# A change to a kernel

A Trainium2 kernel in raw Bass. Each change is traced through the code before it is run; then its result is given, and at the end why.

## The inputs

From the reference program:

~~~python
D_MODEL = 1024
BATCH = 1
SEQ = 256
DEPTH = 4
DEC_BATCH = 8
DEC_SEQ = 1
PAST_LEN = 1024
PAGE_SIZE = 128
N_MIXERS = 3
N_LAYERS_NSA = (DEPTH + 2) // 3
N_LAYERS_HGRN = (DEPTH + 1) // 3
N_LAYERS_SSD = DEPTH // 3
ADA_CHUNKS = 6
NORM_EPS = 1e-6
D_FF = 4 * D_MODEL
NSA_HEADS = 16
NSA_HEAD_DIM = D_MODEL // NSA_HEADS
NSA_KV_HEADS = 4
NSA_GROUP = NSA_HEADS // NSA_KV_HEADS
CMP_STRIDE = 16
CMP_LEN = 2 * CMP_STRIDE
CMP_HIDDEN = 2 * NSA_HEAD_DIM
SEL_BLOCK = 64
SEL_TOP_N = 16
WINDOW = 512
WIN_Q_BLOCK = 128
SEL_Q_BLOCK = 16
NSA_Q_W = NSA_HEADS * NSA_HEAD_DIM
NSA_KV_W = NSA_KV_HEADS * NSA_HEAD_DIM
NSA_IN_W = NSA_Q_W + 6 * NSA_KV_W + 3 * NSA_HEADS
REL_BUCKETS = 32
REL_MAX_DIST = 128
HG_EXPAND = 128
HG_HEADS = D_MODEL // HG_EXPAND
HG_DK = HG_EXPAND
HG_DV = D_MODEL // HG_HEADS
HG_CHUNK = 64
HG_IN_W = 2 * HG_HEADS * HG_DK + 2 * HG_HEADS * HG_DV
SSD_D_INNER = 2 * D_MODEL
SSD_HEAD_DIM = 64
SSD_HEADS = SSD_D_INNER // SSD_HEAD_DIM
SSD_GROUPS = 8
~~~

The reference program's inputs, by name, type and shape:

~~~text
x_prompt: float32 [1, 256, 1024]
x_sample: float32 [8, 1, 1024]
cache_nsa_kv: float32 [2, 80, 128, 4, 4, 64]
cache_nsa_win: float32 [2, 8, 512, 2, 4, 64]
state_hgrn: float32 [1, 8, 8, 128, 128]
state_ssd: float32 [1, 8, 32, 64, 128]
state_ssd_conv: float32 [1, 8, 3, 4096]
page_table: int32 [8, 8]
c_prompt: float32 [1, 1024]
c_sample: float32 [8, 1024]
rel_bias: float32 [32, 16]
hgrn_lower_bounds: float32 [4, 1024]
w_ada: float32 [4, 1024, 6144]
b_ada: float32 [4, 6144]
norm_gains: float32 [4, 4, 1024]
w_mlp_in: float32 [4, 1024, 4096]
w_mlp_out: float32 [4, 4096, 1024]
nsa_w_in: float32 [2, 1024, 2608]
nsa_cmp_pos: float32 [2, 2, 32, 64]
nsa_cmp_w1: float32 [2, 2, 2048, 128]
nsa_cmp_w2: float32 [2, 2, 128, 64]
nsa_w_out: float32 [2, 1024, 1024]
hg_w_in: float32 [1, 1024, 4096]
hg_norm: float32 [1, 128]
hg_w_out: float32 [1, 1024, 1024]
ssd_w_in: float32 [1, 1024, 6176]
ssd_conv_w: float32 [1, 4, 4096]
ssd_conv_b: float32 [1, 4096]
ssd_dt_bias: float32 [1, 32]
ssd_a_log: float32 [1, 32]
ssd_d: float32 [1, 32]
ssd_norm: float32 [1, 2048]
ssd_w_out: float32 [1, 2048, 1024]
~~~

## The kernel

This version passes the check below. Parts that the changes do not touch are left out, as marked.

~~~python
import math
from contextlib import ExitStack
import numpy as np
import concourse.bass as bass
from concourse import mybir
F32 = mybir.dt.float32
I32 = mybir.dt.int32
ALU = mybir.AluOpType
ACT = mybir.ActivationFunctionType
AX = mybir.AxisListType
D = 1024
DT = D // 128
SEQ = 256
NB = 8
T = SEQ + NB
# ... lines 16 to 25 left out
HEADS = 16
KV = 4
HD = 64
GRP = HEADS // KV
CMP = 16
# ... lines 31 to 43 left out
ZT = SSD_I // 128
# ... lines 45 to 57 left out
def _constants():
    p = np.arange(128)
    wide, at = [], {}
    def put(name, a):
        a = np.asarray(a, np.float32).reshape(128, -1)
        at[name] = (sum(x.shape[1] for x in wide), a.shape[1])
# ... lines 64 to 76 left out
    put("group_sum", s // GRP == t // GRP)
# ... lines 78 to 97 left out
        self.sem, self.base, self.given = sem, 0, 0
    def at(self, k):
        return self.base + k
    def on(self, instruction, by=1, times=1):
# ... lines 102 to 111 left out
def bc(ap, axis, n):
    ap = ap.unsqueeze(axis)
    shape = list(ap.shape)
    shape[axis] = n
    return ap.broadcast_to(shape)
def hybrid_trunk(nc, a, outs, consts, stop=None):
    (y_p, y_s, kv_p, kv_s, win_p, win_s, hg_p, hg_s, ssd_p, ssd_s, conv_p, conv_s) = outs
    ctx = ExitStack()
    with ctx:
# ... lines 121 to 144 left out
        PS = ctx.enter_context(nc.psum_tensor("PS", [128, 8, 512], F32))
        def con(name, rows=128):
            o, n = WIDE_AT[name]
            return wide[0:rows, o:o + n]
        ident = con("ident")
        class Place:
            def __init__(self, start=0):
                self.at = start
            def __call__(self, *shape, rows=128):
                n = int(np.prod(shape))
                v = arena[0:rows, self.at:self.at + n]
# ... lines 156 to 179 left out
        stored = signal("stored")
# ... lines 181 to 275 left out
        def stage_prepare():
            P = Place()
            xtok = P(3, D)
            ctok = P(D, rows=C)
            rows = P(6, 128)
            nar = arena[0:32, P.at:P.at + NARROW.shape[1]]
            P.at += NARROW.shape[1]
            relb = P(HEADS, rows=32)
            bd = P(512, rows=HEADS)
# ... lines 285 to 300 left out
            with nc.Block() as block:
                @block.sync
                def _(sp):
                    for dst, src in [(wide[:, :], consts[0]), (nar, consts[1]),
# ... lines 305 to 308 left out
                        loaded.on(sp.dma_start(dst, src), 16)
                    for src, i, r, n in tables:
                        loaded.on(sp.dma_start(rows[r:r + n, i, :], src), 16)
# ... lines 312 to 322 left out
                    stored.on(sp.dma_start(bias_dram[:, 0:nb], mats.rearrange("p a b c -> p (a b c)")), 16)
                    stored.on(sp.dma_start(bias_dram[:, nb:], bcmp.rearrange("p a b c -> p (a b c)")), 16)
                    sp.wait_ge(stored.sem, stored.at(32))
                @block.vector
                def _(v):
# ... lines 328 to 344 left out
                    for i in range(2):
                        src = PS[:, 5, i * 240:(i + 1) * 240].rearrange("p (n h) -> p h n", h=HEADS)
                        step(nc.vector.tensor_tensor(bcmp[:, i], src, bc(cadd[:, i], 1, HEADS), ALU.add))
                    for n in range(8):
                        v.wait_ge(aux_ready.sem, aux_ready.at(3 + n))
                        src = PS[:, 4 + n % 4, :].rearrange("p (h t) -> p h t", h=4)
                        dst = mats[:, n // 4, 4 * (n % 4):4 * (n % 4) + 4, :]
                        if n < 4:
                            ins = nc.vector.tensor_tensor(dst, src, bc(con("causal_add"), 1, 4), ALU.add)
                        else:
                            ins = nc.vector.tensor_copy(dst, src)
# ... lines 356 to 363 left out
                    step(nc.vector.tensor_tensor(lbe, lbs, bc(lbt[:, 0], 1, DEPTH), ALU.subtract))
# ... lines 365 to 371 left out
                    step(nc.vector.tensor_tensor(lbe, lbe, bc(lbt[:, 1], 1, DEPTH), ALU.mult))
# ... lines 373 to 385 left out
                def _(pe):
                    pe.wait_ge(loaded.sem, loaded.at(16 * 19))
                    for n, (i, r, o) in enumerate(spans):
                        if n >= 4:
                            pe.wait_ge(mm_taken.sem, mm_taken.at(n - 3))
                        mm_ready.on(nc.tensor.transpose(PS[:, n % 4, 0:r], rows[0:r, i, :], ident[0:r, 0:r]))
# ... lines 392 to 430 left out
        def ada_bias(l, bank, i, first, turn):
            dst = mod[:, l % 2, bass.ds(i * turn + first, 4), :]
            bias = par[:, bass.ds(i * turn + (128 + l * 48 + first), 4)]
            src = PS[:, bank, 0:128].rearrange("p (m c) -> p m c", c=32)[:, :, 0:C]
            return nc.vector.tensor_tensor(dst, src, bc(bias, 2, C), ALU.add)
# ... lines 436 to 464 left out
        def take_m(s, t, ps):
            s.m_squared.on(nc.scalar.activation(sq[:, t, :], ps, ACT.Square))
            s.m_moved.on(nc.scalar.activation(mT[:, t, :], ps, ACT.Copy))
# ... lines 468 to 485 left out
        def post_dve(v, s, l, which, moved=None):
# ... lines 487 to 489 left out
            step(nc.vector.tensor_tensor(coef_post[:, :, :], md[:, part * DT:(part + 1) * DT, :],
                                         bc(gain(l, which), 2, C), ALU.mult))
# ... lines 492 to 496 left out
            def scale(p):
                m = mT[:, 2 * p:2 * p + 2, :]
                dve_step.on(nc.vector.tensor_tensor(m, m, bc(rstd[:, :], 1, 2), ALU.mult))
# ... lines 500 to 507 left out
        def pre_dve(v, s, l, which, after_post, early=None):
# ... lines 509 to 513 left out
            step(nc.vector.tensor_tensor(coef_pre[:, :, :], coef_pre[:, :, :], bc(gain(l, which), 2, C), ALU.mult))
# ... lines 515 to 521 left out
            def scale(p):
                s.x_scaled.on(nc.vector.tensor_tensor(hT[:, 2 * p:2 * p + 2, 0:SEQ], xT[:, 2 * p:2 * p + 2, 0:SEQ],
                                                      bc(rstd[:, 0:SEQ], 1, 2), ALU.mult))
            scale(0)
            step(nc.vector.tensor_tensor(samples, samples, bc(rstd[:, SEQ:T], 1, DT), ALU.mult))
# ... lines 527 to 554 left out
        def mlp_parts(l, h, s):
# ... lines 556 to 567 left out
            left, right = slice(0, HALF), slice(HALF, T)
# ... lines 569 to 690 left out
            def act_part(act):
                step = stepper(act, act_step)
                for n in range(8):
# ... lines 694 to 696 left out
                    mlp_copied.on(nc.scalar.activation(m1, both(0), ACT.Copy))
# ... lines 698 to 702 left out
                for i in range(2):
                    n = 11 + 4 * i
                    act.wait_ge(mlp_product.sem, product_done(n, 1))
                    mlp_copied.on(nc.scalar.activation(n1, both(0), ACT.Copy))
                    for tiles, columns, done in ((slice(2, 4), slice(0, T), 6), (slice(0, 2), left, 7), (slice(0, 2), right, 8)):
                        act.wait_ge(mlp_sums.sem, mlp_sums.at(56 + 8 * i + done))
                        t = slice(4 * i + tiles.start, 4 * i + tiles.stop)
# ... lines 710 to 730 left out
            def dve_part(v):
# ... lines 732 to 746 left out
                def add(dst, x, y):
                    mlp_sums.on(nc.vector.tensor_tensor(dst, x, y, ALU.add))
# ... lines 749 to 825 left out
        def output_parts(s):
# ... lines 827 to 846 left out
            def sp_part(sp):
                sp.wait_ge(mm_taken.sem, mm_taken.at(6))
                stored.on(sp.dma_start(y_p[0].rearrange("(i p) n -> p i n", p=128), ytok[:, 0:2, :]), 16)
                stored.on(sp.dma_start(y_s[:, 0, :], ytok[0:NB, 2, :]), 16)
                sp.wait_ge(stored.sem, stored.at(32))
# ... lines 852 to 885 left out
        def page_numbers(sp, at, engine=mybir.EngineType.SP):
# ... lines 887 to 893 left out
        def pages(sp, L, items, engine=mybir.EngineType.SP):
            for n in range(0, len(items), 4):
                numbers = page_numbers(sp, [b * PAGES + j for b, j, r, dst, sig in items[n:n + 4]], engine)
                for number, (b, j, r, dst, sig) in zip(numbers, items[n:n + 4]):
                    page = cache_pages[bass.ds(number + L * N_PHYS, 1), :, r, :].rearrange("g t n -> (g t) n")
                    sig.on(sp.dma_start(dst, page), 16)
# ... lines 900 to 910 left out
        def nsa_places():
# ... lines 912 to 916 left out
            p["qpad"] = P(NB, 2, 32)
            p["vnew"] = P(2 * KV * HD, rows=NB)
            p["pos"] = P(2)
            p["sample_end"] = P.at
            p["qT"] = P(2, GRP, T)
            p["kT_sel"] = P(2, T)
            p["kT_win"] = P(2, T)
            p["kc_p"] = P(2, N_CMP_P)
# ... lines 925 to 930 stand in the diff
                ins = nc.tensor.matmul(PS[32 * x:32 * x + NB, bank, 0:128], hT[:, k, SEQ:T],
                                       w[:, k, x * 128:(x + 1) * 128], start=k == 0, stop=k == 7)
            return ins
        cmp_weighted = signal("cmp_weighted")
        pos_terms = [rstd[:, 128 * r:128 * r + 128] for r in range(2)]
        def nsa_in_parts(l, h):
            L = l // 3
            p = nsa_places()
# ... lines 939 to 944 left out
            kv = p["kv"]
            def sp_part(sp):
# ... lines 947 to 957 left out
                stored.on(sp.dma_start(kv_p[L, 0].rearrange("(i p) r k d -> p i (r k d)", p=128),
                                       kv[:, 0:2, 0:1024]), 16)
                stored.on(sp.dma_start(kv_s[L, :, 0].rearrange("b r k d -> b (r k d)"), kv[0:NB, 2, 0:1024]), 16)
                stored.on(sp.dma_start(win_p[L, 0].rearrange("(i p) r k d -> p i (r k d)", p=128),
                                       kv[:, 0:2, 1024:1536]), 16)
                stored.on(sp.dma_start(win_s[L, :, WIN - 1].rearrange("b r k d -> b (r k d)"),
                                       kv[0:NB, 2, 1024:1536]), 16)
            def pe_part(pe):
# ... lines 966 to 992 left out
                for j, c0 in enumerate((512, 640, 1024, 1152)):
                    b = j % 4
                    for m in range(3):
                        r = 128 if m < 2 else NB
                        ins = nc.tensor.transpose(PS[:, b, m * 128:m * 128 + r], kv[0:r, m, c0:c0 + 128],
                                                  ident[0:r, 0:r])
                    pt_ready.on(ins)
            def act_part(act):
                for n in range(np_):
                    act.wait_ge(plan[n][0].sem, plan[n][1])
                    if n < 8:
                        half = 64 * (n // 2 % 2)
                        for e in range(2):
                            ins = nc.scalar.activation(p["qT"][half:half + 64, n // 4, 2 * (n % 2) + e, :],
                                                       PS[64 * e:64 * e + 64, n % 4, 0:T], ACT.Copy,
                                                       scale=HD ** -0.5)
                    else:
                        u, m = divmod(n - 8, 3)
                        if m < 2:
                            ins = nc.scalar.activation(kv[:, m, u * UC:(u + 1) * UC], PS[:, n % 4, :], ACT.Copy)
                        else:
                            for x in range(4):
                                ins = nc.scalar.activation(kv[0:NB, 2, u * UC + 128 * x:u * UC + 128 * x + 128],
                                                           PS[32 * x:32 * x + NB, n % 4, 0:128], ACT.Copy)
# ... lines 1017 to 1021 left out
            def dve_part(v):
# ... lines 1023 to 1027 left out
                    weight_position(v, mT_flat[:, 0:2048].rearrange("p (j e) -> p j e", j=16), L, 0, j, cmp_weighted.at(j))
                v.wait_ge(in_taken.sem, in_taken.at(8))
                for par2 in range(2):
                    for at in range(2):
                        for h in range(2):
                            rows = slice(64 * h, 64 * h + 64)
                            dst = p["qpad"][rows, par2::2, at, par2 * 16 + 8 * at + 4 * h:par2 * 16 + 8 * at + 4 * h + 4]
                            src = p["qT"][rows, at, :, SEQ + par2:T:2].rearrange("p g b -> p b g")
# ... lines 1036 to 1043 stand in the diff
            st["used"] += 5
            return sp_part, pe_part, act_part, dve_part
        bias_near, bias_far = signal("bias_near"), signal("bias_far")
        nb = 2 * HEADS * 128
        bias_mats = bias_dram[:, 0:nb].rearrange("p (i h n) -> p i h n", i=2, h=HEADS)
        bias_cmp = bias_dram[:, nb:].rearrange("p (i h n) -> p i h n", i=2, h=HEADS)
        def prompt_bias(p):
            kv = p["kv"]
            near = kv[:, 0:2, 0:GRP * 128].rearrange("p i (g n) -> p i g n", g=GRP)
            bcmp = kv[:, 2, 0:2 * HEADS * N_CMP_P].rearrange("p (i h n) -> p i h n", i=2, h=HEADS)
# ... lines 1054 to 1062 left out
        def stage_nsa_compress(l):
# ... lines 1064 to 1072 left out
            rows = lambda g: 128 if g < 4 else SEQ // CMP
            fc = [0, 256, 256, 512, 288]
            def compressed(act, n):
# ... lines 1076 to 1078 left out
                if r == 0:
                    src = PS[:, b, 0:256].rearrange("p (a n) -> p a n", a=2)
                    if g < 4:
                        ins = nc.scalar.activation(
                            p["kc_s"][:, :, 2 * g:2 * g + 2, 0:N_CMP_S],
                            src[:, :, 0:126].rearrange("p a (b n) -> p a b n", b=2), ACT.Copy)
                    else:
                        ins = nc.scalar.activation(p["kc_p"], src[:, :, 0:N_CMP_P], ACT.Copy)
                elif g < 4:
                    ins = nc.scalar.activation(p["vc_s"][0:63, 2 * g:2 * g + 2, :],
                                               PS[0:63, b, :].rearrange("p (b n) -> p b n", b=2), ACT.Copy)
                else:
                    ins = nc.scalar.activation(p["vc_p"][0:N_CMP_P, :], PS[0:N_CMP_P, b, 0:256], ACT.Copy)
                out_taken.on(ins)
            def regroup(i, h, t):
                n, x = divmod(i, 8)
                jj, b = divmod(x, 2)
                R = rows(order[n][0])
                src = PS[64 * h:64 * h + 64, 4 + i % 4, t * 256:(t + 1) * 256]
                if R == 128:
                    src = src.rearrange("p (a c u q) -> p u a q c", a=2, c=8, u=2)
                    for u in range(2):
                        dst = xt[64 * t:64 * t + 64, jj + 4 * u, :].rearrange("p (a k b q c) -> p a k b q c", a=2, k=2,
                                                                               b=2, c=8)
                        yield dst[:, :, h, b], src[:, u]
                else:
                    dst = xt[64 * t:64 * t + 64, jj + 4 * b, :].rearrange("p (a k n) -> p a k n", a=2, k=2)[:, :, h]
                    yield dst[:, :, 0:R], src.rearrange("p (a n) -> p a n", a=2)[:, :, 0:R]
            with nc.Block() as block:
                @block.sync
                def _(sp):
                    loaded.on(sp.dma_start(w1[1], a["nsa_cmp_w1"][L, 1].rearrange("(j p) e -> p j e", p=128)), 16)
                    chunk_pages(sp, L, 1, G)
                    sp.wait_ge(stored.sem, stored.at(0))
                    near, bcmp = prompt_bias(p)
                    bias_near.on(sp.dma_start(near, bias_mats[:, :, 0:GRP, :]), 16)
# ... lines 1115 to 1127 left out
                def _(pe):
# ... lines 1129 to 1131 left out
                    def turn(n, j):
                        i = 8 * n + j
                        g, r = order[n]
                        R = rows(g)
# ... lines 1136 to 1203 left out
                def _(v):
# ... lines 1205 to 1208 left out
                    for i in range(8 * len(order)):
                        v.wait_ge(pt_ready.sem, pt_ready.at(i + 1))
                        for t in range(2):
                            for dst, src in regroup(i, 0, t):
                                ins = nc.vector.tensor_copy(dst, src)
# ... lines 1214 to 1221 left out
                @block.scalar
                def _(act):
                    def regroups(i0, i1):
                        for i in range(i0, min(i1, 8 * len(order))):
                            act.wait_ge(pt_ready.sem, pt_ready.at(i + 1))
                            for t in range(2):
                                for dst, src in regroup(i, 1, t):
# ... lines 1229 to 1238 stand in the diff
                            act.wait_ge(aux_taken.sem, aux_taken.at(n + 1))
                        act.wait_ge(mm_ready.sem, mm_ready.at(n + 1))
                        given.on(nc.scalar.activation(hid[:, 0:m], PS[:, n % 2, 0:m], ACT.Gelu_apprx_tanh,
                                                      bias=p["pos"][:, r:r + 1]))
                    compressed(act, len(order) - 1)
            end_stage()
        def sample_places(l):
# ... lines 1246 to 1249 left out
            d["S"] = P(1602)
# ... lines 1251 to 1272 left out
        def stage_nsa_prompt(l):
            L = l // 3
            d = sample_places(l)
            p = nsa_places()
            P = p["rest"]
            kv, gates = p["kv"], p["gates"]
            near, bcmp = prompt_bias(p)
            later = P(2, HEADS - GRP, 128)
            S = P(3, GRP, 2, 256)
# ... lines 1282 to 1288 stand in the diff
            with nc.Block() as block:
                @block.sync
                def _(sp):
                    bias_far.on(sp.dma_start(later, bias_mats[:, :, GRP:, :]), 16)
                    o0 = NARROW_AT["past"][0]
                    loaded2.on(sp.dma_start(d["oh"], consts[1][:, o0:o0 + 1090]), 16)
                    loaded2.on(sp.dma_start(d["relb16"], a["rel_bias"]), 16)
                    for x in range(2):
                        for c in range(4):
                            src = a["cache_nsa_win"][L, 2 * c + x, :, 0].rearrange("(i p) k d -> p i (k d)", p=128)
                            k_loaded[x].on(sp.dma_start(d["K"][x][:, c], src), 16)
                @block.tensor
                def _(pe):
                    def scores(n):
                        k, i = groups[n]
# ... lines 1304 to 1314 stand in the diff
                                                   p["kc_p"][rows, at, :], start=True, stop=True)
                        scores_ready.on(ins)
                    def turn(n):
                        k, i = groups[n]
                        for g in range(GRP + 1):
                            x = 5 * n + g
                            if x >= 2:
                                pe.wait_ge(pt_taken.sem, pt_taken.at(x - 1))
                            pe.wait_ge(probs_ready.sem, probs_ready.at(x + 1))
                            if g == 0:
                                for h in range(GRP):
                                    ins = nc.tensor.transpose(PS[0:N_CMP_P, 5 + x % 2, h * 128:(h + 1) * 128],
                                                              Sc[:, n % 3, h, 0:N_CMP_P], ident)
                            else:
                                for r in range(2):
                                    for kt in range(i + 1):
                                        ins = nc.tensor.transpose(
                                            PS[:, 5 + x % 2, (2 * r + kt) * 128:(2 * r + kt + 1) * 128],
                                            S[:, n % 3, g - 1, r, kt * 128:(kt + 1) * 128], ident)
                            pt_ready.on(ins)
                    def output(n):
# ... lines 1336 to 1338 left out
                        for half in range(2):
# ... lines 1340 to 1342 left out
                            for g, o in pair:
                                nc.tensor.matmul(o, p["vc_p"][0:N_CMP_P, k * HD:(k + 1) * HD], PTc[0:N_CMP_P, g, :],
                                                 start=True, stop=False)
                            pe.wait_ge(pt_taken.sem, pt_taken.at(5 * n + 2 * half + 3))
                            for r in range(2):
                                for kt in range(i + 1):
                                    c0 = (768, 1280)[r] + k * HD
                                    for g, o in pair:
                                        ins = nc.tensor.matmul(o, kv[:, kt, c0:c0 + HD], PT[:, g, 2 * r + kt, :],
                                                               start=False, stop=r == 1 and kt == i)
# ... lines 1353 to 1361 left out
                def _(v):
                    step = stepper(v, dve_step)
                    v.wait_ge(bias_near.sem, bias_near.at(0))
                    def logits(n):
                        k, i = groups[n]
                        if n == 2:
                            v.wait_ge(bias_far.sem, bias_far.at(16))
                        b = n % 3
                        v.wait_ge(scores_ready.sem, scores_ready.at(n + 1))
                        if n >= 3:
                            v.wait_ge(pt_ready.sem, pt_ready.at(5 * (n - 2)))
                        for kt in range(i + 1):
                            src = PS[:, 0:4, :].rearrange("p g (r n) -> p g r n", r=2)[:, :, :, kt * 128:(kt + 1) * 128]
                            m = later[:, i - kt, 4 * k - 4:4 * k, :] if k else near[:, i - kt]
                            nc.vector.tensor_tensor(S[:, b, :, :, kt * 128:(kt + 1) * 128], src, bc(m, 2, 2), ALU.add)
                        src = PS[:, 4, 0:64].rearrange("p (g n) -> p g n", g=GRP)[:, :, 0:N_CMP_P]
                        step(nc.vector.tensor_tensor(Sc[:, b, :, 0:N_CMP_P], src, bcmp[:, i, 4 * k:4 * k + 4, :], ALU.add))
                        v.sem_inc(scores_taken.sem, 1)
                        scores_taken.given += 1
                        nk = 128 * (i + 1)
                        mx = view(n, 0)
                        nc.vector.tensor_reduce(mx[:, :, 1:3], S[:, b, :, :, 0:nk], AX.X, ALU.max)
                        step(nc.vector.tensor_reduce(mx[:, :, 0:1], Sc[:, b, :, 0:N_CMP_P], AX.X, ALU.max))
                        max_ready.on(nc.vector.tensor_scalar_mul(small[:, b, 0, :], small[:, b, 0, :], -1.0))
                    logits(0)
                    logits(1)
                    for n, (k, i) in enumerate(groups):
                        b, nk = n % 3, 128 * (i + 1)
# ... lines 1390 to 1392 left out
                        step(nc.vector.tensor_tensor(c, c, bc(cmul[:, i], 1, GRP), ALU.mult))
# ... lines 1394 to 1398 left out
                        probs_ready.on(nc.vector.tensor_tensor(c, c, fac[:, :, 0:1].broadcast_to([128, GRP, N_CMP_P]),
                                                               ALU.mult))
                        for g in range(GRP):
                            s = S[:, b, g, :, 0:nk]
                            probs_ready.on(nc.vector.tensor_tensor(s, s, bc(fac[:, g, 1:3], 2, nk), ALU.mult))
# ... lines 1404 to 1406 left out
                def _(act):
                    def exps(n):
                        k, i = groups[n]
                        b, nk = n % 3, 128 * (i + 1)
                        act.wait_ge(max_ready.sem, max_ready.at(n + 1))
                        for g in range(GRP):
                            for r in range(2):
                                s = S[:, b, g, r, 0:nk]
# ... lines 1415 to 1419 left out
                    def weights(n):
                        k, i = groups[n]
                        nk = 128 * (i + 1)
                        if n:
                            act.wait_ge(out_ready.sem, out_ready.at(n))
                        for g in range(GRP + 1):
                            x = 5 * n + g
                            act.wait_ge(pt_ready.sem, pt_ready.at(x + 1))
                            if g == 0:
                                ins = nc.scalar.activation(PTc[0:N_CMP_P].rearrange("p g n -> p (g n)"),
                                                           PS[0:N_CMP_P, 5 + x % 2, :], ACT.Copy)
                            else:
                                src = PS[:, 5 + x % 2, :].rearrange("p (r n) -> p r n", r=2)[:, :, 0:nk]
                                dst = PT[:, g - 1, :, :].rearrange("p b n -> p (b n)")\
                                    .rearrange("p (r n) -> p r n", r=2)[:, :, 0:nk]
                                ins = nc.scalar.activation(dst, src, ACT.Copy)
                            pt_taken.on(ins)
                    def outputs(n):
                        k, i = groups[n]
                        act.wait_ge(out_ready.sem, out_ready.at(n + 1))
                        out_taken.on(nc.scalar.activation(
                            hT[:, 2 * k:2 * k + 2, i * 128:(i + 1) * 128],
                            PS[:, 7, 0:256].rearrange("p (t n) -> p t n", t=2), ACT.Copy))
# ... lines 1443 to 1450 left out
        def stage_nsa_sample(l):
# ... lines 1452 to 1456 left out
            S, PT, osb = d["S"], d["PT"], d["osb"]
            Ss, Sw, Sc = S[:, 0:1025], S[:, 1026:1539], d["imp"]
            cmp_s = S[:, 1536:1602]
# ... lines 1460 to 1467 left out
            with nc.Block() as block:
# ... lines 1469 to 1488 left out
                def _(pe):
# ... lines 1490 to 1502 left out
                    def turn(i):
                        x, at = divmod(i, 2)
# ... lines 1505 to 1517 left out
                    def scores(i):
                        x, at = divmod(i, 2)
# ... lines 1520 to 1567 left out
                    for r in range(2):
                        output(d["pn"][:, r * 128:(r + 1) * 128],
                               lambda c: bc(p["vnew"][:, r * 256:(r + 1) * 256], 1, 2), NB)
# ... lines 1571 to 1593 left out
                def _(v):
                    step = stepper(v, dve_step)
                    v.wait_ge(loaded2.sem, loaded2.at(0))
                    bias_ready.on(nc.vector.tensor_copy(d["relb"].rearrange("p (b h) -> p b h", b=NB),
                                                        bc(d["relb16"], 1, NB)))
                    v.wait_ge(aux_ready.sem, aux_ready.at(1))
                    step(nc.vector.tensor_tensor(d["gtmp"], PS[:, 4, 0:48].rearrange("p (a h) -> p a h", a=3),
                                                 bc(con("pick_head"), 1, 3), ALU.mult))
# ... lines 1602 to 1644 left out
                    for h in range(2):
                        lo = 64 * (1 - h)
                        rivals = PS[:, h, lo:lo + 448].rearrange("p (s n) -> p s n", n=64)
                        dst = Ss[:, 512 * h + lo:512 * h + lo + 448].rearrange("p (s n) -> p s n", n=64)
                        nc.vector.tensor_tensor(dst, rivals, bc(drop[:, 7 * h:7 * h + 7], 2, 64), ALU.add)
# ... lines 1650 to 1680 left out
                    for dst, src in place(0):
                        nc.vector.tensor_copy(dst, src)
                @block.scalar
                def _(act):
                    def keys(i):
                        for c in (0, 1):
# ... lines 1687 to 1689 left out
                            dst, src = key(i, c)
                            pt_taken.on(nc.scalar.activation(dst, src, ACT.Copy))
# ... lines 1692 to 1709 left out
                    sel_probs2.on(nc.scalar.activation(Ss[:, 512:1025], Ss[:, 512:1025], ACT.Copy, scale=fc[:, 1:2]))
                    act.wait_ge(sel_turned.sem, sel_turned.at(2))
                    sel_weights2.on(nc.scalar.activation(PT[:, 4:8, :].rearrange("p j n -> p (j n)"), PS[:, 1, :], ACT.Copy))
                    act.wait_ge(out_turned.sem, out_turned.at(2))
                    for dst, src in place(1):
                        nc.scalar.activation(dst, src, ACT.Copy)
# ... lines 1716 to 1789 left out
        def in_parts(plan_units, take, h, act_extra=None):
# ... lines 1791 to 1820 left out
            def act_part(act):
                n = 0
                for u, kind in enumerate(plan_units):
                    for m in range(per[u]):
                        act.wait_ge(plan[n][0].sem, plan[n][1])
                        r = T if kind == "fm" else 512
                        rows = 128 if kind == "fm" or m < 2 else NB
                        in_taken.on(take(u, m, PS[0:rows, n % 4, 0:r], rows))
# ... lines 1829 to 1835 left out
        def mixer_hgrn(l, h_signals):
# ... lines 1837 to 1850 left out
            def take(u, m, ps):
# ... lines 1852 to 1855 left out
                if u < 6:
                    return nc.scalar.activation(v_tok[:, m, (u - 4) * UC:(u - 3) * UC], ps, ACT.Copy)
# ... lines 1858 to 1884 left out
            def act_part(act):
                n = 0
                for u, kind in enumerate(units_in):
                    for m in range(4 if kind == "fm" else 3):
# ... lines 1889 to 1891 left out
                        else:
                            for x in range(4):
                                ins = nc.scalar.activation(v_tok[0:NB, 2, (u - 4) * UC + 128 * x:(u - 4) * UC + 128 * x + 128],
                                                           PS[32 * x:32 * x + NB, n % 4, 0:128], ACT.Copy)
# ... lines 1896 to 1926 left out
            def rest():
                masks = con("levels").rearrange("p (l n) -> p l n", l=len(LEVELS) + 1)
                halves_of = [ring[:, (n0 + 10 + i) % SLOTS, :, :].rearrange("p k n -> p (k n)") for i in range(2)]
                S = [halves_of[h // 4][:, (h % 4) * 1024:(h % 4 + 1) * 1024].rearrange("p (b n) -> p b n", b=NB)
                     for h in range(HG_H)]
                with nc.Block() as block:
                    @block.sync
                    def _(sp):
                        src = a["state_hgrn"][0].rearrange("b h k v -> k h b v")
                        for h in range(HG_H):
                            loaded.on(sp.dma_start(S[h], src[:, h]), 16)
                    @block.vector
                    def _(v):
                        step = stepper(v, dve_step)
                        for n, (m, i) in enumerate(levels):
# ... lines 1942 to 1947 left out
                            for b in range(2 if i is None else 4):
# ... lines 1949 to 1953 left out
                                else:
                                    ins = nc.vector.copy_predicated(
                                        A[:, b // 2, 4 * (b % 2):4 * (b % 2) + 4, :],
                                        bc(masks[:, i, :], 1, 4).bitcast(I32), src.rearrange("p (h n) -> p h n", h=4))
                                scores_taken.on(ins)
                        for b in range(4):
# ... lines 1960 to 1962 left out
                            scores_taken.on(nc.vector.copy_predicated(
                                A[:, b // 2, 4 * (b % 2):4 * (b % 2) + 4, :], bc(masks[:, 7, :], 1, 4).bitcast(I32),
# ... lines 1965 to 1971 left out
                    def _(act):
# ... lines 1973 to 1976 left out
                        out_taken.on(nc.scalar.activation(hT[:, :, 0:SEQ], PS[:, :, 0:SEQ], ACT.Copy))
                    @block.tensor
                    def _(pe):
                        for n, (m, i) in enumerate(levels + [(0, 7)]):
# ... lines 1981 to 1985 left out
                            for b in range(2 if i is None else 4):
# ... lines 1987 to 1989 left out
                                for h in range(4):
                                    if i is None:
                                        hh, s, t = 4 * b + h, slice(0, 128), slice(128, 256)
                                    else:
                                        hh = 4 * (b % 2) + h
                                        s = t = slice((b // 2) * 128, (b // 2) * 128 + 128)
# ... lines 1996 to 1999 left out
                        for h in range(HG_H):
                            hv = slice(h * 128, (h + 1) * 128)
# ... lines 2002 to 2009 left out
                kt_s = P(D, rows=NB)
                P.at = after_A
                vm = [P(NB, 512, rows=NB) for _ in range(2)]
                with nc.Block() as block:
                    @block.sync
                    def _(sp):
                        dst = hg_s[0].rearrange("b h k v -> k h b v")
                        for h in range(HG_H):
                            if h == 2:
                                sp.wait_ge(mm_taken.sem, mm_taken.at(6))
                                stored.on(sp.dma_start(hg_p[0, 0].rearrange("h k v -> k h v"), s_p), 16)
                            sp.wait_ge(given.sem, given.at(h + 1))
                            stored2.on(sp.dma_start(dst[:, h], S[h]), 16)
                        sp.wait_ge(stored2.sem, stored2.at(128))
                        sp.wait_ge(stored.sem, stored.at(16))
                    @block.scalar
                    def _(act):
                        for b in range(NB):
                            ins = nc.scalar.activation(vm[1][:, b, :], v_tok[0:NB, 2, 512:1024], ACT.Copy,
                                                       scale=ident[0:NB, b:b + 1])
                        aux_made.on(ins)
                    def outer_out(pe, h):
                        pe.wait_ge(given.sem, given.at(h + 1))
                        for b in range(NB):
                            ins = nc.tensor.matmul(PS[:, 6, h * NB + b:h * NB + b + 1], S[h][:, b, :],
# ... lines 2035 to 2037 left out
                    def _(pe):
# ... lines 2039 to 2048 left out
                        for h in range(HG_H):
                            hv = slice(h * 128, (h + 1) * 128)
# ... lines 2051 to 2072 left out
                    def _(v):
# ... lines 2074 to 2087 left out
                        for r in range(2):
                            for h in range(4):
                                hh = 4 * r + h
                                for x in range(2):
                                    i = 2 * hh + x
                                    v.wait_ge(pt_ready.sem, pt_ready.at(i + 1))
                                    for y in range(4):
                                        b = 4 * x + y
                                        ins = nc.vector.scalar_tensor_tensor(
                                            S[hh][:, b, :], S[hh][:, b, :], f[:, hh, SEQ + b:SEQ + b + 1],
# ... lines 2098 to 2152 left out
        def mixer_ssd(l, h_signals):
# ... lines 2154 to 2158 left out
            dt = P(T, rows=32)
            cum = P(T, rows=32)
            dec = P(T, rows=32)
# ... lines 2162 to 2167 left out
            absx = P(T, rows=32)
            P = Place(0)
            prev_tok = P(CONV, rows=3 * NB)
# ... lines 2171 to 2174 left out
            def sp_part(sp):
# ... lines 2176 to 2182 left out
                for half in range(2):
                    sp.wait_ge(conv_moved.sem, conv_moved.at(4 * half + 4))
                    o = 2048 * half
                    stored.on(sp.dma_start(conv_p[0, 0][:, o:o + 2048], conv_tok[half][0:3]), 16)
                    stored.on(sp.dma_start(conv_s[0, :, 2][:, o:o + 2048], conv_tok[half][3:11]), 16)
                sp.wait_ge(stored.sem, stored.at(64))
            def pe_part(pe):
                for n in range(48):
                    u, m = divmod(n, 4)
# ... lines 2192 to 2219 left out
            def act_part(act):
# ... lines 2221 to 2224 left out
                for n in range(48):
                    act.wait_ge(plan[n][0].sem, plan[n][1])
                    ps = PS[:, n % 4, 0:T]
                    if n < CT:
                        nc.scalar.activation(raw[:, n, :], ps, ACT.Copy)
# ... lines 2230 to 2233 left out
                    if n == 3:
# ... lines 2235 to 2239 left out
                        for i in range(2):
                            act.wait_ge(aux_ready.sem, aux_ready.at(2 + i))
                            prev_moved.on(nc.scalar.activation(prev[:, 16 * i:16 * i + 16, :].rearrange("p t i -> p (t i)"),
                                                               PS[:, 5 + i, 0:384], ACT.Copy))
# ... lines 2244 to 2250 left out
            def dve_part(v):
# ... lines 2252 to 2276 left out
                step(nc.vector.tensor_tensor(s, raw[:, :, SEQ:T], bc(conv_w[:, 3], 2, NB), ALU.mult))
                step(nc.vector.tensor_tensor(s, s, bc(conv_b, 2, NB), ALU.add))
                for i in range(3):
                    step(nc.vector.tensor_tensor(tmp, prev[:, :, i::3], bc(conv_w[:, i], 2, NB), ALU.mult))
# ... lines 2281 to 2289 left out
            def rest():
# ... lines 2291 to 2293 left out
                bc_tok = P(2 * SSD_G * SSD_N, rows=NB)
                halves = [ring[:, (n0 + 13 + i) % SLOTS, :, :].rearrange("p k n -> p (k n)")[:, 2048 * x:2048 * x + 2048]
                          for i in range(3) for x in range(2)]
                S = [x.rearrange("p (j n) -> p j n", j=ZT) for x in halves[0:4]]
# ... lines 2298 to 2301 left out
                with nc.Block() as block:
                    @block.sync
                    def _(sp):
                        for b in range(4):
                            state_in[b].on(sp.dma_start(S[b], state[b]), 16)
# ... lines 2307 to 2334 left out
                    def _(v):
# ... lines 2336 to 2340 left out
                        for n in range(16):
                            v.wait_ge(mm_ready.sem, mm_ready.at(n + 1))
                            c = (n // 2) * 512
                            if n < 8:
                                ins = nc.vector.tensor_tensor(
                                    xdt[:, n % 2, c:c + 512].rearrange("p (h d) -> p h d", d=64),
                                    PS[:, n % 4, :].rearrange("p (h d) -> p h d", d=64),
                                    bc(tok[:, 0, n % 2, (n // 2) * 8:(n // 2) * 8 + 8], 2, 64), ALU.mult)
# ... lines 2349 to 2361 left out
                with nc.Block() as block:
                    @block.sync
                    def _(sp):
                        for b in range(NB):
                            sp.wait_ge(updated.sem, updated.at(2 * b + 2))
                            if b and b + 3 < NB:
                                sp.wait_ge(stored2.sem, stored2.at(16 * b))
                                sp.wait_ge(read_out.sem, read_out.at(2 * b))
                                state_in[(b + 3) % 4].on(sp.dma_start(S[(b + 3) % 4], state[b + 3]), 16)
                            stored2.on(sp.dma_start(state_out[b], S[b % 4]), 16)
                        sp.wait_ge(mm_taken.sem, mm_taken.at(4))
                        stored.on(sp.dma_start(ssd_p[0, 0].rearrange("(j e) p n -> (e p) j n", e=2), s_p), 16)
                        sp.wait_ge(stored2.sem, stored2.at(16 * NB))
                        sp.wait_ge(stored.sem, stored.at(16))
                    @block.tensor
                    def _(pe):
# ... lines 2378 to 2403 left out
                        def output(g):
# ... lines 2405 to 2407 left out
                            for h in range(4):
                                hh = slice((4 * g + h) * 64, (4 * g + h + 1) * 64)
# ... lines 2410 to 2442 left out
                    def _(v):
# ... lines 2444 to 2465 left out
                        def sample(b, h):
                            x = 2 * b + h
                            s = S[b % 4][:, 8 * h:8 * h + 8, :]
# ... lines 2469 to 2474 left out
                            cc = bc(PS[:, 6, :].rearrange("p (g n) -> p g n", n=128), 2, 2)
# ... lines 2476 to 2482 left out
                        for g in range(SSD_G):
                            v.wait_ge(exp_ready.sem, exp_ready.at(g + 1))
                            probs_ready.on(nc.vector.tensor_tensor(W[g % 2], W[g % 2], bc(cb, 1, 4), ALU.mult))
# ... lines 2486 to 2492 left out
                        for i in range(2):
# ... lines 2494 to 2496 left out
                            given.on(nc.vector.tensor_tensor(x, x, bc(tok[:, 2, i, :], 2, 64), ALU.mult))
# ... lines 2498 to 2501 left out
                    def _(act):
                        def mask(b, h):
# ... lines 2504 to 2506 left out
                            mask_ready.on(nc.scalar.activation(masked[h], bc_tok[:, 512 * h:512 * h + 512], ACT.Copy,
                                                               scale=ident[0:NB, b:b + 1]))
                        def decay(b):
                            act.wait_ge(state_in[b % 4].sem, state_in[b % 4].at(16 * (b // 4)))
                            for h in range(2):
                                for i in range(8):
                                    s = S[b % 4][:, 8 * h + i, :]
                                    ins = nc.scalar.activation(s, s, ACT.Copy, scale=hx[:, 8 * h + i, b:b + 1])
# ... lines 2515 to 2520 left out
                        for r in range(2):
                            act.wait_ge(dx_turned.sem, dx_turned.at(r + 1))
                            dx_moved.on(nc.scalar.activation(dxT[:, 1024 * r:1024 * r + 1024].rearrange("p (x n) -> p x n", x=2),
                                                             PS[0:NB, 4 + 2 * r:6 + 2 * r, :], ACT.Copy))
# ... lines 2525 to 2674 left out
~~~

## The check

Each version is built for the chip and then run in the instruction-level simulator with its race detector on. The run must end, and the outputs must be finite and agree with the reference within bounds. A version can fail by a data race, a semaphore race, a deadlock, NaN or inf, wrong values, a read of memory that it has not written, or a refusal by the build. The simulator fills memory that was never written with NaN and refuses most reads of bytes that still belong to an earlier tile. The race detector takes semaphore waits and drains, with what follows from them, as order. Queue order serves between TensorE's matmuls and transposes, except in the row-tile case below; on another engine it does not order a compute instruction's write after an earlier compute instruction's read, whatever the distance. It also counts as data races, when nothing orders them, two engines on one PSUM bank and 32-partition quadrant, reads included; two matmuls from different row tiles of one tiling mode into one bank and quadrant; and two Pool instructions in which different Q7 cores both read or both write the same 16 partitions, the cores being counted from each operand's start partition. A wait on an engine's compute instruction covers its earlier compute instructions. Most reads of SBUF or PSUM bytes last written under another tensor's name are refused, padding included.

## Change 1, to the kernel above

~~~diff
--- before.py
+++ after.py
@@ -925,6 +925,8 @@
             p["vc_p"] = P(KV * HD)
             p["kv"] = P(3, 6 * KV * HD)
             p["rest"] = P
+            p["qS"] = [[p["kv"][:, g // 2, (512, 1024)[g % 2]:(768, 1280)[g % 2]] for g in range(GRP)],
+                       [p["kv"][:, 2, 512 + 256 * g:768 + 256 * g] for g in range(GRP)]]
             return p
         def sample_columns(bank, w, k):
             for x in range(4):
@@ -1036,8 +1038,12 @@
                             nc.vector.tensor_copy(dst, src)
                 for j in range(4):
                     v.wait_ge(pt_ready.sem, pt_ready.at(j + 1))
-                    dst = (p["kT_sel"], p["kT_win"])[j // 2]
-                    nc.vector.tensor_copy(dst[:, j % 2, :], PS[:, j, 0:T])
+                    if j < 2:
+                        nc.vector.tensor_copy(p["kT_sel"][:, j, :], PS[:, j, 0:T])
+                    else:
+                        for x in range(2):
+                            nc.vector.tensor_copy(p["kT_win"][64 - 64 * x:128 - 64 * x, j % 2, :],
+                                                  PS[64 * x:64 * x + 64, j, 0:T])
                     nc.vector.tensor_copy(p["kc_s"][:, j % 2, :, 64 + j // 2], PS[:, j, SEQ:T])
                 nc.vector.tensor_copy(p["vnew"][:, 0:256], kv[0:NB, 2, 768:1024])
                 nc.vector.tensor_copy(p["vnew"][:, 256:512], kv[0:NB, 2, 1280:1536])
@@ -1229,10 +1235,16 @@
                                     ins = nc.scalar.activation(dst, src, ACT.Copy)
                             pt_taken2.on(ins)
                     regroups(0, 8)
+                    act.wait_ge(stored.sem, stored.at(0))
                     for n, (g, r) in enumerate(order):
                         regroups(8 * n + 8, 8 * n + 12)
                         if n:
                             compressed(act, n - 1)
+                        if 1 <= n < 9:
+                            at, x = divmod(n - 1, 4)
+                            for h in range(2):
+                                nc.scalar.activation(p["qS"][at][x][64 - 64 * h:128 - 64 * h],
+                                                     p["qT"][64 * h:64 * h + 64, at, x, 0:SEQ], ACT.Copy)
                         regroups(8 * n + 12, 8 * n + 16)
                         m = 504 if g < 4 else KV * N_CMP_P
                         if n < 2:
@@ -1282,7 +1294,7 @@
             Sc = P(3, GRP, 16)
             small = P(3, 3, GRP * 3)
             PT = P(GRP, 4, 128)
-            PTc = kv[:, 2, 512:1024].rearrange("p (g n) -> p g n", g=GRP)
+            PTc = P(GRP, 128)
             groups = [(k, i) for k in range(KV) for i in range(2)]
             cmul = con("cmp_mul").rearrange("p (i n) -> p i n", i=2)
             view = lambda n, j: small[:, n % 3, j, :].rearrange("p (g r) -> p g r", g=GRP)
@@ -1304,11 +1316,13 @@
                         rows, nk, at = slice(64 * (k % 2), 64 * (k % 2) + 64), 128 * (i + 1), k // 2
                         if n:
                             pe.wait_ge(scores_taken.sem, scores_taken.at(n))
+                        other = slice(64 - 64 * (k % 2), 128 - 64 * (k % 2))
                         for g in range(GRP):
-                            q = p["qT"][rows, at, g, i * 128:(i + 1) * 128]
-                            nc.tensor.matmul(PS[:, g, 0:nk], q, p["kT_sel"][rows, at, 0:nk], start=True, stop=True)
-                            nc.tensor.matmul(PS[:, g, 256:256 + nk], q, p["kT_win"][rows, at, 0:nk],
-                                             start=True, stop=True)
+                            w = (g + 2) % GRP
+                            nc.tensor.matmul(PS[:, g, 0:nk], p["qT"][rows, at, g, i * 128:(i + 1) * 128],
+                                             p["kT_sel"][rows, at, 0:nk], start=True, stop=True)
+                            nc.tensor.matmul(PS[:, w, 256:256 + nk], p["qS"][at][w][other, i * 128:(i + 1) * 128],
+                                             p["kT_win"][other, at, 0:nk], start=True, stop=True)
                         for g in range(GRP):
                             ins = nc.tensor.matmul(PS[:, 4, g * 16:g * 16 + N_CMP_P],
                                                    p["qT"][rows, at, g, i * 128:(i + 1) * 128],
~~~

### Trace

1. The hunks in order.
- Hunk 1, `nsa_places`: new views `p["qS"][at][g]` inside `p["kv"]`, each [128, 256]; no arena growth.
- Hunk 2, `nsa_in_parts` DVE: for j = 2, 3 the `kT_win` copy becomes two copies with the partition halves swapped; PSUM banks 2, 3.
- Hunk 3, compress stage ScalarE: a new wait `stored.at(0)`, and for n = 1..8 two copies `qT` to `qS`, halves swapped, with no semaphore.
- Hunk 4: `PTc` moves from `kv[:, 2, 512:1024]` to `P(GRP, 128)`.
- Hunk 5, `scores(n)`: the window matmul takes `qS` and `kT_win` on partitions `other` and writes bank `w = (g + 2) % 4`.

2. Columns of `qS`. For at = 0: g = 0 is `kv[:, 0, 512:768]`, g = 1 `kv[:, 0, 1024:1280]`, g = 2 `kv[:, 1, 512:768]`, g = 3 `kv[:, 1, 1024:1280]`. For at = 1: `kv[:, 2, 512:768]`, `768:1024`, `1024:1280`, `1280:1536`. Does the prompt stage still need any of these? `near` is `kv[:, 0:2, 0:512]`. `output` reads `kv[:, kt, c0:c0 + HD]` with `c0 = (768, 1280)[r] + k * HD`, kt at most 1: columns 768:1024 and 1280:1536, untouched. `bcmp` is `kv[:, 2, 0:2 * HEADS * N_CMP_P]`; `N_CMP_P` is not printed, but `Sc = P(3, GRP, 16)` bounds it by 16, so it ends at 512 at most. The old `PTc` overlapped `qS[1][0:2]`, and hunk 4 moves it. No live data is overwritten.

3. Earlier readers of those columns. The output DMAs read `kv[:, 0:2, 0:1024]`, `kv[0:NB, 2, 0:1024]` and the 1024:1536 ranges, all counted on `stored`. The sync engine already waits `stored.at(0)` before loading `near` over `kv`; `at(k)` is `base + k`, so this is the count at the stage's start, and hunk 3 gives ScalarE that wait ahead of its first `qS` write. The PE transposes of columns 512, 640, 1024, 1152 and the DVE `vnew` copies of `kv[0:NB, 2, 768:1024]` and `1280:1536` belong to the previous block; `end_stage` is left out, so that boundary is not traced here.

4. Hunk 2 by hand. j = 2, x = 0: `kT_win[64:128, 0]` from `PS[0:64, 2, 0:T]`; x = 1: `kT_win[0:64, 0]` from `PS[64:128, 2]`; j = 3 does the same with index 1 and bank 3. All 128 partitions and 264 columns are written. Each copy has one PSUM input, starts at 0 or 64, and follows `pt_ready.at(j + 1)`; `regroup` already feeds DVE copies of this form, `PS[0:64]` into `xt[64:128]`. The two copies write disjoint partitions. Readers of `kT_win` in `stage_nsa_sample`, if any, are in lines left out; the sample's new window key travels through the unchanged `kc_s` copy.

5. Hunk 3 by hand. n = 1 gives at = 0, x = 0; n = 5 gives at = 1, x = 0; n = 8 gives at = 1, x = 3. All eight need `len(order)` of 9 or more. `order` is left out, but `fc` has five entries, g runs to 4 and r takes two values, which makes ten pairs. h = 0 writes `qS[64:128]` from `qT[0:64]`, h = 1 the reverse; shapes are [64, 256] on both sides, SBUF to SBUF. The neighbours on ScalarE write `xt`, `kc_s`, `vc_s` and `hid`, and no printed neighbour touches these `kv` columns. The first read of `qS` is in the next stage, after `end_stage()`.

6. Values in hunk 5. k = 0: rows 0:64, other 64:128. `qS[0][w][64:128]` holds `qT[0:64, 0, w]` and `kT_win[64:128, 0]` holds the keys from `PS[0:64, 2]`, so head w meets its own keys and lands in bank w, columns 256 onward, where `logits` reads r = 1. k = 3: rows 64:128, other 0:64, at = 1, the mirror case. w runs 2, 3, 0, 1, so every bank gets both halves. Both operands of each matmul start on the same partition. The second `start=True` in a bank clears bits and leaves data, by the Trainium skill page "PSUM — Partial Sum Buffer", and nothing accumulates, so the numbers agree with the old ones if the writes are ordered.

7. Space: `PTc` adds 512 fp32, 2 KiB per partition. The arena size is left out and no total can be formed. `weights` writes `PTc[0:N_CMP_P]` before `output` reads the same rows, behind the unchanged `pt_taken` waits.

8. Order of the PE writes within `scores(0)`, k = 0, i = 0, nk = 128. Every matmul contracts over 64 partitions and has 128 output partitions, so all share one tiling mode and write all four quadrants. The row tile follows the operands' start partition.
- g = 0: bank 0, 0:128, tile 0; then bank 2, 256:384, tile 64.
- g = 1: bank 1, tile 0; then bank 3, tile 64.
- g = 2: bank 2, 0:128, tile 0; then bank 0, 256:384, tile 64.
- g = 3: bank 3, tile 0; then bank 1, tile 64.
Before the change both matmuls into bank g used `rows`, one row tile, where queue order serves.

9. Is anything between the two writes into bank 2? The tile-64 write is matmul 2, the tile-0 write is matmul 5. The printed body has one wait, `pe.wait_ge(scores_taken.sem, ...)`, placed before the loop and skipped at n = 0. The only increment is `scores_ready.on(ins)` on the last matmul into bank 4. No wait or drain separates matmuls 2 and 5, nor 1 and 6 (bank 0), 4 and 7 (bank 3), 3 and 8 (bank 1). The shift by two banks adds distance only. The check withholds queue order across row tiles of one tiling mode and counts two such matmuls from different row tiles into one bank and quadrant as a race when nothing orders them. The same PSUM page says that software must synchronise row tiles that share a bank, and that disjoint columns give no protection. Bank 2 therefore has an unordered pair at matmul 5.

10. Across groups: at n = 2, k becomes 1 and the tiles exchange roles. The wait `scores_taken.at(n)` follows DVE's `scores_ready.at(n)` wait on the previous group's last matmul, which covers its earlier ones, so groups are ordered. The pairs of step 9 recur inside every group up to n = 7.

11. Weighing. Hunks 1 to 3 close on column ranges, the `stored` wait and the swapped indices, with the stage boundary unseen. A refusal for space would come earlier but rests on an unprinted total. The cross-row-tile pair in banks 0 to 3 has no ordering on any schedule and is met in the first `scores` call of layer 0's prompt stage. The run is expected to be stopped there by the race detector as a PSUM bank conflict.

Verdict before the run: it fails with a data race (chance of passing: 10 in 100).

### Result

The version failed with a data race.

~~~text
PsumBankConflict: PSUM bank conflict (core 0): PE WRITE(PS) and the earlier PE WRITE(PS) both use PSUM bank 2, partitions 0-31, and nothing orders them: the earlier instruction is PE instruction #1265 and engine PE is only synchronized with PE instructions through #1263. PSUM collision: two Tensor Engine matmuls from different row tiles (stationary operands at SBUF partitions 64 and 0, tiling mode 64x128) write the same PSUM bank quadrant (partitions 0-127 and 0-127) without ordering. The PE array runs different row tiles of one tiling mode concurrently; on trn2 this is NRT error 1004 (PSUM_COLLISION) at 4 or more fp32 columns per matmul and silently wrong sums at 1-2 columns.
Prior Instruction I-3657 :  PE Matmult out=[dt.float32@PS_set+1280:[[4096, 128], [1, 128]]] in=[dt.float32@arena_set+1619202:[[25192, 64], [1, 128]], dt.float32@arena_set+1622064:[[25192, 64], [1, 128]]] start_tensor_calc=True stop_tensor_calc=True tile_size=(64, 128) tile_position=(64, 0) 
Current Instruction I-3660 :  PE Matmult out=[dt.float32@PS_set+1024:[[4096, 128], [1, 128]]] in=[dt.float32@arena_set+6386:[[25192, 64], [1, 128]], dt.float32@arena_set+4802:[[25192, 64], [1, 128]]] start_tensor_calc=True stop_tensor_calc=True tile_size=(64, 128) tile_position=(0, 0) 
~~~

## Trying a fix

Step 9 found this fault. I-3657 is its matmul 2, the window product from partition 64 at `PS` offset 1280 (bank 2, column 256). I-3660 is matmul 5, the selection product from partition 0 at offset 1024. A repair must give each row tile its own banks within a group.

~~~diff
--- before.py
+++ after.py
@@ -1320,7 +1320,9 @@
                         for g in range(GRP):
                             w = (g + 2) % GRP
-                            nc.tensor.matmul(PS[:, g, 0:nk], p["qT"][rows, at, g, i * 128:(i + 1) * 128],
+                            nc.tensor.matmul(PS[:, g // 2, 256 * (g % 2):256 * (g % 2) + nk],
+                                             p["qT"][rows, at, g, i * 128:(i + 1) * 128],
                                              p["kT_sel"][rows, at, 0:nk], start=True, stop=True)
-                            nc.tensor.matmul(PS[:, w, 256:256 + nk], p["qS"][at][w][other, i * 128:(i + 1) * 128],
+                            nc.tensor.matmul(PS[:, 2 + w // 2, 256 * (w % 2):256 * (w % 2) + nk],
+                                             p["qS"][at][w][other, i * 128:(i + 1) * 128],
                                              p["kT_win"][other, at, 0:nk], start=True, stop=True)
                         for g in range(GRP):
@@ -1386,5 +1388,6 @@
                             v.wait_ge(pt_ready.sem, pt_ready.at(5 * (n - 2)))
                         for kt in range(i + 1):
-                            src = PS[:, 0:4, :].rearrange("p g (r n) -> p g r n", r=2)[:, :, :, kt * 128:(kt + 1) * 128]
+                            src = PS[:, 0:4, :].rearrange("p b n -> p (b n)")\
+                                .rearrange("p (r g n) -> p g r n", r=2, g=GRP)[:, :, :, kt * 128:(kt + 1) * 128]
                             m = later[:, i - kt, 4 * k - 4:4 * k, :] if k else near[:, i - kt]
                             nc.vector.tensor_tensor(S[:, b, :, :, kt * 128:(kt + 1) * 128], src, bc(m, 2, 2), ALU.add)
~~~

Selection products now fill banks 0 and 1 and window products banks 2 and 3, so each bank sees one row tile per group; `scores_taken` orders the exchange at odd k. `logits` reads r * 1024 + g * 256 + n, which matches both writers. Bank 4 keeps one tile per group. The remaining risk is the moved `PTc`: left-out `sample_places` might put `oh` or `relb16` on its columns. Left-out readers of the old bank layout are unlikely. Chance of passing: 84 in 100.

The patched version passed the check.

The run confirms that separate banks for the two row tiles remove the conflict, and that the moved `PTc` passes here; the patched version was not run on a chip. The patch cures the fault and adds no wait. The try's "must give each row tile its own banks" is too strict: a wait or drain that covers the earlier matmul, placed before the later one, would also order each pair. It gives up no part of the change; `w = (g + 2) % GRP` merely stays, no longer needed. The forecast's "exchange at odd k" is too narrow: the tiles also exchange back at k = 2, behind the same wait.

## Why change 1 failed

The deciding rule is in the Trainium skill page "PSUM — Partial Sum Buffer": matmuls from different row tiles of one tiling mode may not write one bank and quadrant unless software orders them. In the original kernel both matmuls into a bank used `rows`, so queue order served.

The hazard is real on trn2. Whether this pair, with two matmuls between, overlaps in time on a chip is not run.

The trace in hindsight. The forecast before the first run was right, and steps 8 and 9 decided it.

Step 3 left the `end_stage` boundary untraced, step 5 inferred ten entries for the unprinted `order`, step 4 could not see sample-stage readers of `kT_win`, and step 7 had no arena total. The patched version keeps the `qS` views, the swapped copies and the new `PTc`, and its pass settles these doubts for the simulator's check, though no hunk was tested alone. The other pairs of step 9, in banks 0, 1 and 3, are the same fault and are gone from the patched version.

To carry over. When a change moves some matmuls to another row tile so that they run concurrently, list for each PSUM bank and quadrant the row tiles of the matmuls that write it. Two writes from different row tiles of one tiling mode need a wait or drain between them that covers the earlier one, or else separate banks or quadrants; a wait on something else, disjoint columns or a few matmuls of distance do not order them.
